# Reordering startup loads, weight splitting, norms and GQA head preparation so that the engines overlap more

A Trainium2 kernel in raw Bass, reviewed for correctness before it was run.

## The reference

~~~python
import jax, jax.numpy as jnp
from jax import lax
import numpy as np
D_MODEL = 1024
BATCH = 1
SEQ = 256
DEPTH = 2
GRID_W = 64
NA_HEADS = 16
NA_HEAD_DIM = D_MODEL // NA_HEADS
WIN_H = 8
WIN_W = 16
GQA_Q_HEADS = 16
GQA_KV_HEADS = 4
GQA_HEAD_DIM = D_MODEL // GQA_Q_HEADS
ROPE_THETA = 10000.0
Q_BLOCK = 128
D_FF = D_MODEL * 7 // 2
N_EXPERTS = 8
TOP_K = 2
EPS = 1e-6
N_EVEN = (DEPTH + 1) // 2
N_ODD = DEPTH // 2
kernel_name = "hybrid_natten_axial_gqa_moe_encoder"
def rmsnorm(x, g):
    xf = x.astype(jnp.float32)
    y = xf * lax.rsqrt(jnp.mean(xf * xf, axis=-1, keepdims=True) + EPS)
    return (y * g.astype(jnp.float32)).astype(x.dtype)
def rope_1d(x, pos):
    half = x.shape[-1] // 2
    freqs = ROPE_THETA ** (-jnp.arange(half, dtype=jnp.float32) / half)
    ang = pos.astype(jnp.float32)[:, None] * freqs[None, :]
    cos = jnp.cos(ang)[:, None, :]
    sin = jnp.sin(ang)[:, None, :]
    xf = x.astype(jnp.float32)
    x1, x2 = xf[..., :half], xf[..., half:]
    out = jnp.concatenate([x1 * cos - x2 * sin, x2 * cos + x1 * sin], axis=-1)
    return out.astype(x.dtype)
def axial_rope(x, row_pos, col_pos):
    half = x.shape[-1] // 2
    return jnp.concatenate([rope_1d(x[..., :half], row_pos),
                            rope_1d(x[..., half:], col_pos)], axis=-1)
def swiglu(h, w_gate, w_up, w_down):
    return (jax.nn.silu(h @ w_gate) * (h @ w_up)) @ w_down
def neighborhood_attention(h, w_qkv, rpb, w_o):
    B, S, D = h.shape
    rows = S // GRID_W
    kh = min(WIN_H, rows)
    qkv = (h @ w_qkv).reshape(B, rows, GRID_W, 3, NA_HEADS, NA_HEAD_DIM)
    q = qkv[..., 0, :, :] * (NA_HEAD_DIM ** -0.5)
    k = qkv[..., 1, :, :]
    v = qkv[..., 2, :, :]
    cols = jnp.arange(GRID_W)
    col_start = jnp.clip(cols - WIN_W // 2, 0, GRID_W - WIN_W)
    col_idx = col_start[:, None] + jnp.arange(WIN_W)[None, :]
    col_off = col_idx - cols[:, None] + (WIN_W - 1)
    def row_step(args):
        q_r, r = args
        rs = jnp.clip(r - kh // 2, 0, rows - kh)
        k_band = lax.dynamic_slice_in_dim(k, rs, kh, axis=1)
        v_band = lax.dynamic_slice_in_dim(v, rs, kh, axis=1)
        k_nb = k_band[:, :, col_idx]
        v_nb = v_band[:, :, col_idx]
        row_off = rs + jnp.arange(kh) - r + (WIN_H - 1)
        bias = rpb[:, row_off[None, :, None], col_off[:, None, :]]
        s = jnp.einsum('bqhd,biqjhd->bhqij', q_r, k_nb).astype(jnp.float32)
        s = s + bias.astype(jnp.float32)[None]
        p = jax.nn.softmax(s.reshape(B, NA_HEADS, GRID_W, kh * WIN_W), axis=-1)
        p = p.reshape(B, NA_HEADS, GRID_W, kh, WIN_W).astype(v.dtype)
        return jnp.einsum('bhqij,biqjhd->bqhd', p, v_nb)
    o = lax.map(row_step, (q.transpose(1, 0, 2, 3, 4), jnp.arange(rows)))
    o = o.transpose(1, 0, 2, 3, 4).reshape(B, S, NA_HEADS * NA_HEAD_DIM)
    return o @ w_o
def axial_gqa(h, w_qkv, q_g, k_g, w_o):
    B, S, D = h.shape
    nq = GQA_Q_HEADS * GQA_HEAD_DIM
    nkv = GQA_KV_HEADS * GQA_HEAD_DIM
    groups = GQA_Q_HEADS // GQA_KV_HEADS
    qkv = h @ w_qkv
    q = qkv[..., :nq].reshape(B, S, GQA_Q_HEADS, GQA_HEAD_DIM)
    k = qkv[..., nq:nq + nkv].reshape(B, S, GQA_KV_HEADS, GQA_HEAD_DIM)
    v = qkv[..., nq + nkv:].reshape(B, S, GQA_KV_HEADS, GQA_HEAD_DIM)
    q = rmsnorm(q, q_g)
    k = rmsnorm(k, k_g)
    t = jnp.arange(S)
    row_pos = t // GRID_W
    col_pos = t % GRID_W
    q = axial_rope(q, row_pos, col_pos) * (GQA_HEAD_DIM ** -0.5)
    k = axial_rope(k, row_pos, col_pos)
    nb = S // Q_BLOCK
    qb = q.reshape(B, nb, Q_BLOCK, GQA_KV_HEADS, groups, GQA_HEAD_DIM).transpose(1, 0, 2, 3, 4, 5)
    def block(q_blk):
        s = jnp.einsum('bqkgd,bskd->bkgqs', q_blk, k).astype(jnp.float32)
        p = jax.nn.softmax(s, axis=-1).astype(v.dtype)
        return jnp.einsum('bkgqs,bskd->bqkgd', p, v)
    o = lax.map(block, qb)
    o = o.transpose(1, 0, 2, 3, 4, 5).reshape(B, S, nq)
    return o @ w_o
def moe_swiglu(h, w_router, w_gate, w_up, w_down):
    B, S, D = h.shape
    ht = h.reshape(B * S, D)
    logits = (ht @ w_router).astype(jnp.float32)
    top_vals, top_idx = lax.top_k(logits, TOP_K)
    gates = jax.nn.softmax(top_vals, axis=-1)
    gate_full = jnp.sum(jax.nn.one_hot(top_idx, N_EXPERTS, dtype=jnp.float32) * gates[..., None], axis=1)
    y = jnp.zeros((B * S, D), jnp.float32)
    for e in range(N_EXPERTS):
        y = y + gate_full[:, e:e + 1] * swiglu(ht, w_gate[e], w_up[e], w_down[e]).astype(jnp.float32)
    return y.astype(h.dtype).reshape(B, S, D)
def setup_inputs(seed: int = 0) -> dict:
    key = jax.random.key(seed)
    ks = jax.random.split(key, 16)
    f32 = jnp.float32
    D = D_MODEL
    nq = GQA_Q_HEADS * GQA_HEAD_DIM
    nkv = GQA_KV_HEADS * GQA_HEAD_DIM
    def w(k, shape, fan_in):
        return jax.random.normal(k, shape, f32) * (fan_in ** -0.5)
    return {
        "x": jax.random.normal(ks[0], (BATCH, SEQ, D), f32),
        "norm_g": 1.0 + 0.05 * jax.random.normal(ks[1], (DEPTH, 4, D), f32),
        "na_w_qkv": w(ks[2], (N_EVEN, D, 3 * NA_HEADS * NA_HEAD_DIM), D),
        "na_rpb": 0.02 * jax.random.normal(ks[3], (N_EVEN, NA_HEADS, 2 * WIN_H - 1, 2 * WIN_W - 1), f32),
        "na_w_o": w(ks[4], (N_EVEN, NA_HEADS * NA_HEAD_DIM, D), NA_HEADS * NA_HEAD_DIM),
        "gqa_w_qkv": w(ks[5], (N_ODD, D, nq + 2 * nkv), D),
        "gqa_q_norm": 1.0 + 0.05 * jax.random.normal(ks[6], (N_ODD, GQA_HEAD_DIM), f32),
        "gqa_k_norm": 1.0 + 0.05 * jax.random.normal(ks[7], (N_ODD, GQA_HEAD_DIM), f32),
        "gqa_w_o": w(ks[8], (N_ODD, nq, D), nq),
        "ffn_w_gate": w(ks[9], (N_EVEN, D, D_FF), D),
        "ffn_w_up": w(ks[10], (N_EVEN, D, D_FF), D),
        "ffn_w_down": w(ks[11], (N_EVEN, D_FF, D), D_FF),
        "moe_w_router": w(ks[12], (N_ODD, D, N_EXPERTS), D),
        "moe_w_gate": w(ks[13], (N_ODD, N_EXPERTS, D, D_FF), D),
        "moe_w_up": w(ks[14], (N_ODD, N_EXPERTS, D, D_FF), D),
        "moe_w_down": w(ks[15], (N_ODD, N_EXPERTS, D_FF, D), D_FF),
    }
def reference(x, norm_g, na_w_qkv, na_rpb, na_w_o, gqa_w_qkv, gqa_q_norm, gqa_k_norm, gqa_w_o,
              ffn_w_gate, ffn_w_up, ffn_w_down, moe_w_router, moe_w_gate, moe_w_up, moe_w_down):
    h = x
    for i in range(DEPTH):
        j = i // 2
        a = rmsnorm(h, norm_g[i, 0])
        if i % 2 == 0:
            a = neighborhood_attention(a, na_w_qkv[j], na_rpb[j], na_w_o[j])
        else:
            a = axial_gqa(a, gqa_w_qkv[j], gqa_q_norm[j], gqa_k_norm[j], gqa_w_o[j])
        h = h + rmsnorm(a, norm_g[i, 1])
        f = rmsnorm(h, norm_g[i, 2])
        if i % 2 == 0:
            f = swiglu(f, ffn_w_gate[j], ffn_w_up[j], ffn_w_down[j])
        else:
            f = moe_swiglu(f, moe_w_router[j], moe_w_gate[j], moe_w_up[j], moe_w_down[j])
        h = h + rmsnorm(f, norm_g[i, 3])
    return h
_drawn_inputs = setup_inputs
def setup_inputs(seed=0):
    import zlib
    import numpy as np
    out = dict(_drawn_inputs(seed))
    spreads = {}
    factors = {}
    for name, (base, spread) in spreads.items():
        noise = np.random.default_rng([zlib.crc32(name.encode()), seed]).standard_normal(out[name].shape)
        drawn = base * np.exp(spread * noise) if base else spread * noise
        out[name] = __import__('jax').numpy.asarray(drawn.astype(out[name].dtype))
    for name, factor in factors.items():
        out[name] = (out[name] * factor).astype(out[name].dtype)
    return out
~~~

## The kernel before

This version passed the check below.

Parts that the change does not touch are left out, as marked.

~~~python
from contextlib import ExitStack
import numpy as np
import concourse.bass as bass
from concourse import mybir
F32 = mybir.dt.float32
F32R = mybir.dt.float32r
I32 = mybir.dt.int32
ACT = mybir.ActivationFunctionType
ALU = mybir.AluOpType
AX = mybir.AxisListType
P = 128
D = 1024
SEQ = 256
T = SEQ // P
KC = D // P
GRID_W = 64
ROWS = SEQ // GRID_W
HEADS = 16
HD = 64
KV_HEADS = 4
WIN_H, WIN_W = 8, 16
RPB_H, RPB_W = 2 * WIN_H - 1, 2 * WIN_W - 1
D_FF = D * 7 // 2
E = 8
TOP_K = 2
EPS = 1e-6
NQ = HEADS * HD
NKV = KV_HEADS * HD
QKV1 = NQ + 2 * NKV
NORM_HEADS = HEADS + KV_HEADS
MASKED = -1e30
COLS = 512
PK = 4
RAW = 6
SPLIT = 3
STEPS = D_FF // COLS
FFN_PIECES = 6 * STEPS
Q0 = 0
O0 = Q0 + 2 * (3 * D // COLS)
F0 = O0 + 2 * (D // COLS)
Q1 = F0 + FFN_PIECES
O1 = Q1 + 2 * (QKV1 // COLS)
J0 = O1 + 2 * (D // COLS)
JOB_COLS = E + 1
C_IDENT, C_BEFORE, C_ONES, C_IOTA = 0, P, 2 * P, 3 * P
C_TRI = C_IOTA + SEQ
C_COS = C_TRI + E * E
C_SIN = C_COS + T * HD
C_ALL = C_SIN + T * HD
# ... lines 50 to 70 left out
def encoder_kernel(nc, x, norm_g, na_w_qkv, na_rpb, na_w_o, gqa_w_qkv, gqa_q_norm, gqa_k_norm, gqa_w_o,
# ... lines 72 to 74 left out
    with ctx:
        def sb(name, shape, dt=F32, scope=None):
            return (scope or ctx).enter_context(nc.sbuf_tensor(name, shape, dt))
        def sem(name):
            return ctx.enter_context(nc.semaphore(name))
# ... lines 80 to 136 left out
        ffn.enter_context(nc.sbuf_tensor("under_fT", [P, KC, SEQ], F32))
# ... lines 138 to 153 left out
        ffn.close()
        ps = ctx.enter_context(nc.psum_tensor("ps", [P, 8, COLS], F32))
        landed = [sem(f"piece_landed_{i}") for i in range(RAW)]
        hi_ready, lo_ready, piece_used = sem("hi_ready"), sem("lo_ready"), sem("piece_used")
        x_in, cst_in, gain_in = [sem("x_in_0"), sem("x_in_1")], sem("cst_in"), [sem("gain_in_0"), sem("gain_in_1")]
        bias_in, bias_masked, qk_gain_in, wr_in = sem("bias_in"), sem("bias_masked"), sem("qk_gain_in"), sem("wr_in")
        gain_used = sem("gain_used")
        sumsq_ready, meansq_ready, std_ready = sem("sumsq_ready"), sem("meansq_ready"), sem("std_ready")
        nrm_ready, nrm_turned, act_hi_ready, act_ready = (
            sem("nrm_ready"), sem("nrm_turned"), sem("act_hi_ready"), sem("act_ready"))
        h_ready, tile0_done, scaled_ready = sem("h_ready"), sem("tile0_done"), sem("scaled_ready")
        dve_chain = sem("dve_chain")
        qkv_kept = [sem("qkv0_kept"), sem("qkv1_kept")]
        att = [{n: sem(f"{n}_{i}") for n in (
            "scores_ready", "biased", "max_ready", "exp_ready", "probs_ready", "probs_turned", "pT_ready",
            "o_ready", "o_hi_ready", "o_split")} for i in range(2)]
        heads_squared, heads_ms, heads_std, heads_ready, heads_turned, heads_kept = (
            sem("heads_squared"), sem("heads_ms"), sem("heads_std"), sem("heads_ready"), sem("heads_turned"),
            sem("heads_kept"))
        f0 = {n: sem(f"ffn_{n}") for n in ("silu", "hid", "turned", "hT_hi", "hT")}
        fj = {n: sem(f"job_{n}") for n in ("silu", "hid", "turned", "hT_hi", "hT")}
        tok_hi_ready, tok_ready, fT_ready, logits_ready = (
# ... lines 176 to 224 left out
        PRODUCTS = {1: (O0, 0, F0), 3: (Q1 - 2, 4, Q1), 5: (O1, 0, J0)}
        TURN_BANK = {0: 0, 2: 4, 4: 0, 6: 4}
        SUMS = {(0, 0, 0): 1, (0, 1, 0): 2, (7, 0, 0): 21, (7, 1, 0): 22}
        ROOTS = {(0, 0): 1, (0, 1): 2, (7, 0): 15, (7, 1): 16}
# ... lines 229 to 244 left out
        def _(sp):
            def load(n, src, job=0):
                if not isinstance(n, int) or n >= RAW or not isinstance(job, int):
                    sp.wait_ge(lo_ready, job * FFN_PIECES + n - RAW + 1)
                sp.dma_start(raw[:, n % RAW, :, :], src).then_inc(landed[n % RAW], 16)
            def load_expert(job, expert):
                pieces = swiglu_pieces(moe_w_gate[0, expert], moe_w_up[0, expert], moe_w_down[0, expert])
# ... lines 252 to 264 left out
        def _(pool):
            def load_gain(k):
                if k >= 2:
                    pool.wait_ge(gain_used, k - 1)
                g = norm_g[k // 4, k % 4:k % 4 + 1, :]
                pool.dma_start(gain[:, k % 2, :], g.to_broadcast([P, D])).then_inc(gain_in[k % 2], 16)
            pool.dma_start(cst[:], consts).then_inc(cst_in, 16)
            load_gain(0)
            load_gain(1)
            for a in range(2):
                for i in range(ROWS + 2):
                    src = bass.AP(na_rpb.tensor, (WIN_H - ROWS + 1 - a + i) * RPB_W + WIN_W - GRID_W,
                                  [[1, GRID_W], [RPB_H * RPB_W, HEADS], [1, GRID_W]])
                    pool.dma_start(bias[a * GRID_W:(a + 1) * GRID_W, :, i, :], src).then_inc(bias_in, 16)
            pool.wait_ge(bias_in, 2 * (ROWS + 2) * 16)
            edge = GRID_W - WIN_W
            for a in range(2):
                b = bias[a * GRID_W:(a + 1) * GRID_W].rearrange("p h i k -> p (h i) k")
                rows = HEADS * (ROWS + 2)
                pool.affine_select(out=b[:, :, 0:edge], in_=b[:, :, 0:edge], compare_op=ALU.is_ge, fill=MASKED,
                                   base=WIN_W // 2 - GRID_W + 1, pattern=[[0, rows], [1, edge]],
                                   channel_multiplier=1
                                   ).then_inc(bias_masked, 1)
                pool.wait_ge(bias_masked, 2 * a + 1)
                pool.affine_select(out=b[:, :, WIN_W:], in_=b[:, :, WIN_W:], compare_op=ALU.is_ge, fill=MASKED,
                                   base=WIN_W // 2 - 1 - WIN_W + GRID_W - 1, pattern=[[0, rows], [-1, edge]],
                                   channel_multiplier=-1).then_inc(bias_masked, 1)
            for k in range(2, 5):
                load_gain(k)
            for i, g in enumerate((gqa_q_norm, gqa_k_norm)):
                pool.dma_start(qk_gain[:, i, :], g.to_broadcast([P, HD])).then_inc(qk_gain_in, 16)
            for k in range(5, 8):
                load_gain(k)
            pool.dma_start(wr[:], moe_w_router[0].rearrange("(b p) e -> p b e", p=P)).then_inc(wr_in, 16)
        @block.scalar
        def _(act):
            split_at = [0]
            def split_until(end, job=None):
                for n in range(split_at[0], end):
                    base = 0 if job is None else job
                    act.wait_ge(landed[n % RAW], (base * (FFN_PIECES // RAW) + n // RAW + 1) * 16)
                    if n >= SPLIT:
                        act.wait_ge(piece_used, base * FFN_PIECES + n - SPLIT + 1)
                    act.activation(w_hi[:, n % SPLIT], raw[:, n % RAW], ACT.Copy).then_inc(hi_ready, 1)
                split_at[0] = end
            def root(k, t):
                act.wait_ge(meansq_ready, ROOTS[k, t])
                act.activation(std[:, t:t + 1], meansq[:, t:t + 1], ACT.Sqrt).then_inc(std_ready, 1)
            def free_junk(k, t, j):
                if SUMS[k, t, j] > 1:
# ... lines 315 to 322 left out
            def square_product(k, t, j):
# ... lines 324 to 326 left out
                act.activation(junk[:, 0:COLS], ps[:, PRODUCTS[k][1] + 2 * t + j, :], ACT.Square,
                               accum_out=sumsq[:, t, j:j + 1]).then_inc(sumsq_ready, 1)
            def keep_turned(k, t):
                act.wait_ge(nrm_turned, T * (k // 2) + t + 1)
                bank = TURN_BANK[k] + 2 * t
                act.activation(act_hi[:, :, t * P:(t + 1) * P],
                               ps[:, bank:bank + 2, :].rearrange("p b (c n) -> p (b c) n", c=4), ACT.Copy
                               ).then_inc(act_hi_ready, 1)
            def norms(k):
                after = PRODUCTS[k][2]
                act.preload_act_table(ACT.Sqrt)
                square_product(k, 0, 0)
                if k != 3:
                    square_product(k, 1, 0)
                    split_until(after + 1)
                square_product(k, 0, 1)
                root(k, 0)
                square_h(k + 1, 0)
                root(k + 1, 0)
                if k == 3:
                    split_until(after + 1)
                    square_product(k, 1, 0)
                square_product(k, 1, 1)
                root(k, 1)
                if k != 5:
                    keep_turned(k + 1, 0)
                split_until(after + 2)
                square_h(k + 1, 1)
                root(k + 1, 1)
                split_until(after + SPLIT)
                if k != 5:
                    keep_turned(k + 1, 1)
            def attention(i):
                s = att[i]
                units = 2 * HEADS // 4
                for u in range(units + 3):
                    if u >= 3:
                        act.wait_ge(s["o_ready"], u - 2)
                        dst, src = outputs(i, u - 3, act_hi)
                        act.activation(dst, src, ACT.Copy).then_inc(s["o_hi_ready"], 1)
                    if u < units:
                        act.wait_ge(s["max_ready"], u + 1)
                        if i == 1 and u >= 2:
                            act.wait_ge(s["probs_turned"], u - 1)
                        for q in range(4):
                            src = sc[:, u % 2, q, :] if i == 0 else ps[:, 2 * (u % 2) + q // 2,
                                                                      (q % 2) * SEQ:(q % 2 + 1) * SEQ]
                            last = act.activation(sc[:, u % 2, q, :], src, ACT.Exp, bias=nmax[:, u % 2, q:q + 1],
                                                  accum_out=psums[:, u % 2, q:q + 1])
                        last.then_inc(s["exp_ready"], 1)
                    if 1 <= u <= units:
# ... lines 378 to 380 left out
                        act.activation(pT[:, (u - 1) % 2].rearrange("p a n -> p (a n)"),
                                       ps[:, 4:6, :].rearrange("p b n -> p (b n)"), ACT.Copy
                                       ).then_inc(s["pT_ready"], 1)
            def swiglu_both_tiles(base, s_of, job=None):
                pieces, steps = (0, 0) if job is None else (job * FFN_PIECES, job * STEPS)
                for s in range(STEPS):
                    last = first_piece(s) + 3
                    split_until(base + last + 3, job)
                    act.wait_ge(piece_used, pieces + (base + last + 1))
                    act.activation(sil[:], ps[:, 0:4:2, :], ACT.Silu).then_inc(s_of["silu"], 1)
                    if s > 0:
                        split_until(base + min(last + 4, FFN_PIECES), job)
                    act.wait_ge(s_of["turned"], steps + s + 1)
                    act.activation(hT_hi[:, s % 2], ps[:, 0:4:2, :], ACT.Copy).then_inc(s_of["hT_hi"], 1)
                split_until(base + FFN_PIECES, job)
            for t in range(T):
                square_h(0, t)
                root(0, t)
            split_until(SPLIT)
            for t in range(T):
                keep_turned(0, t)
            for j in range(6):
                split_until(min(Q0 + 2 * j + 2 + 2, O0))
                act.wait_ge(piece_used, Q0 + 2 * j + 2)
                b = 4 * (j % 2)
                if j < 4:
                    chunks = slice(4 * (j % 2), 4 * (j % 2) + 4)
                    if j < 2:
                        act.activation(qT[:, chunks, :].rearrange("p b (r c) -> p b r c", c=GRID_W),
                                       rows_of(ps[:, b:b + 4, 0:SEQ]), ACT.Copy, scale=HD ** -0.5
                                       ).then_inc(qkv_kept[0], 1)
                    else:
                        act.activation(kT[:, chunks, :], ps[:, b:b + 4, 0:SEQ], ACT.Copy).then_inc(qkv_kept[0], 1)
                else:
                    act.activation(v0[:, :, (j - 4) * COLS:(j - 3) * COLS], ps[:, b:b + 2, :], ACT.Copy
                                   ).then_inc(qkv_kept[0], 1)
            act.preload_act_table(ACT.Exp)
            split_until(O0 + SPLIT)
            attention(0)
            split_until(F0)
            norms(1)
            act.preload_act_table(ACT.Silu)
            swiglu_both_tiles(F0, f0)
            split_until(Q1)
            norms(3)
            for j in range(3):
                heads = KV_HEADS if j == 0 else 8
                split_until(min(Q1 + 2 * j + 4, O1 + 2))
                act.wait_ge(piece_used, Q1 + 2 * j + 2)
                act.activation(rot_b[:, :, 0:heads * HD], ps[:, 2 * j:2 * j + 2, 0:heads * HD], ACT.Square
                               ).then_inc(heads_squared, 1)
                c0 = qkv1_columns[j]
                act.activation(qkv[:, :, c0:c0 + COLS], ps[:, 2 * j:2 * j + 2, :], ACT.Copy).then_inc(qkv_kept[1], 1)
                act.wait_ge(heads_ms, j + 1)
                act.activation(head_std[:, j, :, 0:heads], head_ms[:, j, :, 0:heads], ACT.Sqrt).then_inc(heads_std, 1)
                act.wait_ge(heads_turned, j + 1)
                src = ps[:, 6:8, :].rearrange("p t (c n) -> p c t n", c=4)
                dst = kT[:, 0:KV_HEADS, :] if j == 0 else qT[:, 4 * (j - 1):4 * j, :]
                act.activation(dst.rearrange("p c (t n) -> p c t n", t=T), src, ACT.Copy).then_inc(heads_kept, 1)
            act.preload_act_table(ACT.Exp)
            split_until(O1 + SPLIT)
            attention(1)
            split_until(J0)
            norms(5)
            act.preload_act_table(ACT.Exp)
            for t in range(T):
                act.wait_ge(nrm_turned, T * 3 + t + 1)
                act.activation(fT[:, :, t * P:(t + 1) * P],
                               ps[:, 4 + 2 * t:6 + 2 * t, :].rearrange("p b (c n) -> p (b c) n", c=4), ACT.Copy
                               ).then_inc(fT_ready, 1)
            for t in range(T):
                act.activation(tok_hi[:, t, :], nrm[:, t, :], ACT.Copy).then_inc(tok_hi_ready, 1)
            act.wait_ge(logits_kept, 1)
            for t in range(T):
                act.activation(gate[:, t, :], logit[:, t, :], ACT.Exp, bias=r1[:, t:t + 1]).then_inc(logits_exp, 1)
            act.preload_act_table(ACT.Silu)
            def keep_gathered(j, bank=6):
                act.wait_ge(gathered, j + 1)
                act.activation(slots(act_hi, 0), gathered_in(bank), ACT.Copy).then_inc(x_hi_ready, 1)
            def start_job(j):
                split_at[0] = J0 + SPLIT if isinstance(j, int) else J0
# ... lines 462 to 467 left out
            def narrow_job(j):
# ... lines 469 to 471 left out
                for s in range(STEPS):
# ... lines 473 to 476 left out
                    act.wait_ge(fj["turned"], j * STEPS + s + 1)
                    act.activation(hT_hi[:, 0, 0, :], ps[:, 2 * (s % 2), :], ACT.Copy).then_inc(fj["hT_hi"], 1)
                keep_gathered(j + 1)
                act.wait_ge(piece_used, j * FFN_PIECES + (J0 + FFN_PIECES))
                act.activation(y_sb[:], ps[:, 4:6, :].rearrange("p b n -> p (b n)"), ACT.Copy).then_inc(y_kept, 1)
            def wide_job(j):
                start_job(j)
# ... lines 484 to 486 left out
                act.wait_ge(gathered2, j + 1)
                act.activation(slots(act_hi, 1), gathered_in(6), ACT.Copy).then_inc(x2_hi_ready, 1)
                swiglu_both_tiles(J0, fj, j)
                keep_gathered(j + 1, 1)
                act.wait_ge(piece_used, j * FFN_PIECES + (J0 + FFN_PIECES))
                act.activation(y_sb[:], ps[:, 4:6, :].rearrange("p b n -> p (b n)"), ACT.Copy)
                act.activation(y_sb2[:], ps[:, 6:8, :].rearrange("p b n -> p (b n)"), ACT.Copy).then_inc(y_kept, 1)
            keep_gathered(0)
            act.wait_ge(wide_ready, 1)
# ... lines 496 to 505 left out
        def _(dve):
            split_at = [0]
            links = [0]
            def link(ins):
                links[0] += 1
                ins.then_inc(dve_chain, 1)
                dve.wait_ge(dve_chain, links[0])
            def split_until(end, job=None):
                for n in range(split_at[0], end):
                    base = 0 if job is None else job
# ... lines 516 to 518 left out
                split_at[0] = end
            def mean_square(k, t, first_half=None):
                dve.wait_ge(sumsq_ready, SUMS[k, t, 0 if first_half is None else 1])
                if first_half is None:
                    ins = dve.tensor_scalar(meansq[:, t:t + 1], sumsq[:, t, 0:1], 1.0 / D, EPS, ALU.mult, ALU.add)
# ... lines 524 to 530 left out
            def normalise(k, t):
                inverse(k, t)
                dve.scalar_tensor_tensor(nrm[:, t, :], h[:, t, :], rstd[:, t:t + 1], gain[:, 0, :],
                                         ALU.mult, ALU.mult).then_inc(nrm_ready, 1)
            def keep_turned(k, t):
                dve.wait_ge(act_hi_ready, T * (k // 2) + t + 1)
                bank = TURN_BANK[k] + 2 * t
# ... lines 538 to 540 left out
            def norms(k):
                n, bank, after = PRODUCTS[k]
                def scale(t, j):
                    dve.wait_ge(sumsq_ready, SUMS[k, t, j])
                    cols = slice(j * COLS, (j + 1) * COLS)
                    dve.tensor_tensor(nrm[:, t, cols], ps[:, bank + 2 * t + j, :], gain[:, 1, cols], ALU.mult
                                      ).then_inc(scaled_ready, 1)
                    if j == 0:
                        link(dve.tensor_scalar(part[:, t:t + 1], sumsq[:, t, 0:1], 1.0 / D, EPS, ALU.mult, ALU.add))
                def add(t):
                    mean_square(k, t, part[:, t:t + 1])
                    scale(t, 1)
                    inverse(k, t)
                    done = 2 * T if t == 1 else 2 if k == 3 else 3
                    dve.wait_ge(scaled_ready, 2 * T * (k // 2) + done)
                    dve.scalar_tensor_tensor(h[:, t, :], nrm[:, t, :], rstd[:, t:t + 1], h[:, t, :],
                                             ALU.mult, ALU.add).then_inc(h_ready, 1)
                    dve.wait_ge(h_ready, T * (k // 2) + t + 1)
                dve.wait_ge(gain_in[1], 16 * (k // 2 + 1))
                dve.wait_ge(gain_in[0], 16 * ((k + 1) // 2 + 1))
                scale(0, 0)
                if k != 3:
                    scale(1, 0)
                    split_until(after + 1)
                add(0)
                mean_square(k + 1, 0)
                normalise(k + 1, 0)
                if k == 3:
                    split_until(after + 1)
                    scale(1, 0)
                add(1)
                if k != 5:
                    keep_turned(k + 1, 0)
                split_until(after + 2)
                mean_square(k + 1, 1)
                normalise(k + 1, 1)
                dve.wait_ge(nrm_ready, T * ((k + 1) // 2 + 1))
                dve.sem_inc(gain_used, 2)
                split_until(after + SPLIT)
                if k != 5:
                    keep_turned(k + 1, 1)
            def attention(i):
                s = att[i]
                units = 2 * HEADS // 4
                for u in range(units + 3):
                    if u < units:
                        a, t = u // 2, u % 2
                        dve.wait_ge(s["scores_ready"], u + 1)
                        banks = ps[:, 2 * (u % 2):2 * (u % 2) + 2, :]
                        if i == 0:
                            if u >= 2:
                                dve.wait_ge(s["probs_turned"], u - 1)
                            for q in range(4):
                                par, b = q // 2, q % 2
                                link_max = dve.tensor_tensor_reduce(
                                    sc[:, u % 2, q, :], banks[:, par, b * SEQ:(b + 1) * SEQ],
                                    bias[:, 4 * a + par + 2 * b, 2 - 2 * t:6 - 2 * t, :].rearrange("p i n -> p (i n)"),
                                    1.0, -3e38, ALU.add, ALU.max, pmax[:, u % 2, q:q + 1])
                            link_max.then_inc(s["biased"], 1)
                            dve.wait_ge(s["biased"], u + 1)
                            dve.tensor_scalar(nmax[:, u % 2, :], pmax[:, u % 2, :], -1.0, None, ALU.mult
                                              ).then_inc(s["max_ready"], 1)
                        else:
                            dve.tensor_reduce(nmax[:, u % 2, :], banks.rearrange("p b (c n) -> p (b c) n", c=2),
                                              AX.X, ALU.max, negate=True).then_inc(s["max_ready"], 1)
                    if 1 <= u <= units:
                        half = (u - 1) % 2
                        dve.wait_ge(s["exp_ready"], u)
                        link(dve.reciprocal(rsums[:, half, :], psums[:, half, :]))
                        for q in range(4):
                            last = dve.tensor_scalar(sc[:, half, q, :], sc[:, half, q, :], rsums[:, half, q:q + 1],
                                                     None, ALU.mult)
                        last.then_inc(s["probs_ready"], 1)
                    if u >= 3:
                        dve.wait_ge(s["o_hi_ready"], u - 2)
                        lo, src = outputs(i, u - 3, act_lo)
                        hi, _ = outputs(i, u - 3, act_hi.bitcast(F32))
                        dve.tensor_tensor(lo, src, hi, ALU.subtract).then_inc(s["o_split"], 1)
            def head_tables():
                dve.wait_ge(qk_gain_in, 32)
                for g, scale in enumerate((HD ** -0.5, 1.0)):
                    for t in range(T):
                        cos = cst[:, C_COS + t * HD:C_COS + (t + 1) * HD]
                        sin = cst[:, C_SIN + t * HD:C_SIN + (t + 1) * HD].rearrange("p (a b f) -> p a b f", a=2, b=2)
                        swapped = qk_sin[:, g, t, :].rearrange("p (a b f) -> p a b f", a=2, b=2)
                        other = qk_gain[:, g, :].rearrange("p (a b f) -> p a b f", a=2, b=2)
# ... lines 627 to 631 left out
            def rotate_heads(j):
                n = KV_HEADS if j == 0 else 8
                g = 1 if j == 0 else 0
                c0 = qkv1_columns[j]
# ... lines 636 to 662 left out
                last.then_inc(heads_ready, 1)
            def swiglu_both_tiles(base, s_of, job=None):
                steps = 0 if job is None else job * STEPS
                for s in range(STEPS):
# ... lines 667 to 670 left out
                    if s > 0:
                        split_until(base + min(last + 4, FFN_PIECES), job)
                    if s == STEPS - 1 and job is not None:
                        build_pick(job + 1, pick2_turned)
                    dve.wait_ge(s_of["hT_hi"], steps + s + 1)
                    dve.tensor_tensor(hT_lo[:, s % 2], ps[:, 0:4:2, :], hT_hi[:, s % 2].bitcast(F32), ALU.subtract
                                      ).then_inc(s_of["hT"], 1)
                split_until(base + FFN_PIECES, job)
            dve.wait_ge(gain_in[0], 16)
            for t in range(T):
                mean_square(0, t)
                normalise(0, t)
            dve.wait_ge(nrm_ready, T)
            dve.sem_inc(gain_used, 1)
            split_until(SPLIT)
            for t in range(T):
                keep_turned(0, t)
            split_until(O0 + SPLIT)
            dve.wait_ge(bias_masked, 4)
            attention(0)
            split_until(F0)
            norms(1)
            swiglu_both_tiles(F0, f0)
            norms(3)
            head_tables()
            for j in range(3):
                split_until(min(Q1 + 2 * j + 4, O1 + 2))
                rotate_heads(j)
            split_until(O1 + SPLIT)
            attention(1)
            split_until(J0)
            norms(5)
            dve.wait_ge(logits_ready, 1)
            link(dve.tensor_copy(logit[:], ps[:, 0, 0:T * E].rearrange("p (t e) -> p t e", t=T)))
            dve.tensor_reduce(r1[:, 0:T], logit[:], AX.X, ALU.max, negate=True).then_inc(logits_kept, 1)
            tri = cst[:, C_TRI:C_TRI + E * E]
            lj = logit[:].unsqueeze(2).to_broadcast([P, T, E, E])
            le = logit[:].unsqueeze(3).to_broadcast([P, T, E, E])
            dve.tensor_tensor(pair[:], lj, le, ALU.is_gt)
            link(dve.tensor_tensor(pair2[:], lj, le, ALU.is_equal))
            link(dve.tensor_tensor(pair2[:].rearrange("p t e j -> p t (e j)"), pair2[:].rearrange("p t e j -> p t (e j)"),
                                   tri.unsqueeze(1).to_broadcast([P, T, E * E]), ALU.mult))
            link(dve.tensor_tensor(pair[:], pair[:], pair2[:], ALU.add))
            link(dve.tensor_reduce(prod8[:], pair[:], AX.X, ALU.add))
            dve.tensor_scalar(chosen[:], prod8[:], float(TOP_K), None, ALU.is_lt).then_inc(chosen_ready, 1)
            dve.wait_ge(chosen_ready, 1)
            dve.wait_ge(logits_exp, T)
# ... lines 718 to 723 left out
            link(dve.scalar_tensor_tensor(pos[:], ps[:, 1, 0:T * E].rearrange("p (t e) -> p t e", t=T), 1.0,
                                          chosen[:], ALU.add, ALU.mult))
            dve.tensor_scalar(wide[:], ps[:, 1, T * E:(T + 1) * E], float(P), None, ALU.is_gt).then_inc(wide_ready, 1)
            dve.tensor_scalar(job_pos[:, :, 0:E], pos[:], -1.0, None, ALU.add)
            dve.memset(job_pos[:, :, E:JOB_COLS], -1.0)
            link(dve.memset(job_gate[:, :, E:JOB_COLS], 0.0))
            def one_hot(first_slot, ready):
                iota = cst[:, C_IOTA + first_slot:C_IOTA + first_slot + P]
                for t in range(T):
                    dve.tensor_scalar(pick[:, t, :], iota, cur[:, 0, t:t + 1], None, ALU.is_equal
                                      ).then_inc(ready, 1)
                    dve.tensor_scalar(pick_g[:, t, :], iota, cur[:, 0, t:t + 1], cur[:, 1, t:t + 1],
                                      ALU.is_equal, ALU.mult).then_inc(ready, 1)
            def build_pick(j, used=None):
                if used is not None:
                    dve.wait_ge(used, j)
# ... lines 740 to 748 left out
            def add_outputs(j):
                dve.wait_ge(scattered, j + 1)
                for t, b in enumerate((4, 2)):
                    dve.tensor_tensor(nrm[:, t, :], nrm[:, t, :],
                                      ps[:, b:b + 2, :].rearrange("p b n -> p (b n)"), ALU.add).then_inc(y_added, 1)
            def start_job(j):
                first = isinstance(j, int)
# ... lines 756 to 799 left out
            add_outputs(E - 1)
            dve.wait_ge(gain_in[1], 16 * 4)
            for t in range(T):
                mean_square(7, t)
                inverse(7, t)
                link(dve.scalar_tensor_tensor(nrm[:, t, :], nrm[:, t, :], rstd[:, t:t + 1], gain[:, 1, :],
                                              ALU.mult, ALU.mult))
                dve.tensor_tensor(h[:, t, :], h[:, t, :], nrm[:, t, :], ALU.add).then_inc(h_ready, 1)
        @block.tensor
        def _(pe):
            def product(out, hi, lo, slot, b, start, stop):
                wh, wl = w_hi[:, slot, b, :], w_lo[:, slot, b, :]
                pe.matmul(out, hi, wh, start=start, stop=False)
                pe.matmul(out, hi, wl, start=False, stop=False)
                return pe.matmul(out, lo, wh, start=False, stop=stop)
            def take(n, job=None):
                pe.wait_ge(lo_ready, (0 if job is None else job * FFN_PIECES) + n + 1)
            def turn_norm(k, t):
                if k == 0 and t == 0:
                    pe.wait_ge(cst_in, 16)
                pe.wait_ge(nrm_ready, T * (k // 2) + t + 1)
                for c in range(KC):
                    ins = pe.transpose(ps[:, TURN_BANK[k] + 2 * t + c // 4, (c % 4) * P:(c % 4 + 1) * P],
                                       nrm[:, t, c * P:(c + 1) * P], ident)
                ins.then_inc(nrm_turned, 1)
            def token_blocks(n, half, t, bank):
                for b in range(PK):
                    c = PK * half + b
                    tok = slice(t * P, (t + 1) * P)
                    last = product(ps[:, bank, :], act_hi[:, c, tok], act_lo[:, c, tok], n % SPLIT, b,
                                   c == 0, c == KC - 1)
                return last
            def two_pieces(n, banks, job=None):
                for half in range(2):
                    take(n + half, job)
# ... lines 835 to 850 left out
            def output_product(n):
                two_pieces(n, lambda t: 2 * t)
                for t in range(T):
                    for half in range(2):
                        if t == 0:
                            take(n + 2 + half)
                        last = token_blocks(n + 2 + half, half, t, 2 * t + 1)
                        if t == 1:
                            last.then_inc(piece_used, 1)
                    if t == 0:
                        last.then_inc(tile0_done, 1)
            def attention(i, kv_chunk, value):
                s = att[i]
                units = 2 * HEADS // 4
                def scores(u):
                    a, t = u // 2, u % 2
                    if u >= 2:
                        pe.wait_ge(s["biased"] if i == 0 else s["exp_ready"], u - 1)
                    for b in range(2):
                        for par in range(2):
                            head = 4 * a + 2 * b + par
                            rows = slice(par * HD, (par + 1) * HD)
                            last = pe.matmul(ps[:, 2 * (u % 2) + par, b * SEQ:(b + 1) * SEQ],
                                             qT[rows, head // 2, t * P:(t + 1) * P],
                                             kT[rows, kv_chunk(head), :], start=True, stop=True)
                    last.then_inc(s["scores_ready"], 1)
                scores(0)
                for u in range(units + 2):
                    if u + 1 < units:
                        scores(u + 1)
                    if 1 <= u <= units:
                        pe.wait_ge(s["probs_ready"], u)
                        if u >= 2:
                            pe.wait_ge(s["pT_ready"], u - 1)
                        for q in range(4):
# ... lines 886 to 903 left out
            def down_blocks(n, s, half, buf, t, bank):
# ... lines 905 to 908 left out
                return last
            def swiglu_both_tiles(base, s_of, first_gate, first_up, job=None):
                steps = 0 if job is None else job * STEPS
                for s in range(STEPS):
# ... lines 913 to 963 left out
            for t in range(T):
                for half in range(2):
# ... lines 966 to 969 left out
                    last.then_inc(tile0_done if t == 0 else piece_used, 1)
            def turn_heads(j):
                pe.wait_ge(heads_ready, j + 1)
                if j > 0:
                    pe.wait_ge(heads_kept, j)
                for t in range(T):
                    for c in range(4):
                        if j == 0:
                            src = kdup[:, t, c].rearrange("p a d -> p (a d)")
                        else:
                            src = qkv[:, t, qkv1_columns[j] + c * P:qkv1_columns[j] + (c + 1) * P]
                        last = pe.transpose(ps[:, 6 + t, c * P:(c + 1) * P], src, ident)
                last.then_inc(heads_turned, 1)
            two_pieces_turning(Q1, lambda t: t, 4)
            two_pieces(Q1 + 2, lambda t: 2 + t)
            turn_heads(0)
            two_pieces(Q1 + 4, lambda t: 4 + t)
            turn_heads(1)
            turn_heads(2)
            pe.wait_ge(heads_kept, 3)
            v_at = NQ + NKV
            attention(1, lambda head: head // 4,
                      lambda c, head: qkv[:, c, v_at + (head // 4) * HD:v_at + (head // 4 + 1) * HD])
            pe.wait_ge(att[1]["o_split"], 8)
            output_product(O1)
            for t in range(T):
                turn_norm(6, t)
            pe.wait_ge(wr_in, 16)
            pe.wait_ge(fT_ready, T)
# ... lines 999 to 1064 left out
            def wide_job(j):
# ... lines 1066 to 1077 left out
                pe.wait_ge(x_ready, j + 1)
                swiglu_both_tiles(J0, fj, first_gate, lambda: pe.wait_ge(pick2T_ready, j + 1), j)
                pe.wait_ge(fj["hT"], j * STEPS + STEPS)
                gather(j + 1, (1, 3))
# ... lines 1082 to 1103 left out
_INS = ["x", "norm_g", "na_w_qkv", "na_rpb", "na_w_o", "gqa_w_qkv", "gqa_q_norm", "gqa_k_norm", "gqa_w_o",
        "ffn_w_gate", "ffn_w_up", "ffn_w_down", "moe_w_router", "moe_w_gate", "moe_w_up", "moe_w_down"]
def kernel(**inputs):
# ... lines 1107 to 1110 left out
    for name in _INS:
        a = np.ascontiguousarray(inputs[name])
        arrays[f"in_{name}"] = a
        args.append(nc.dram_tensor(f"in_{name}", a.shape, mybir.dt.from_np(a.dtype), kind="ExternalInput").ap())
    arrays["in_consts"] = constants()
    args.append(nc.dram_tensor("in_consts", (P, C_ALL), F32, kind="ExternalInput").ap())
    args.append(nc.dram_tensor("out_0", (1, SEQ, D), F32, kind="ExternalOutput").ap())
# ... lines 1118 to 1121 left out
~~~

## The change

The change shortens the stretches in which one engine idles for another. The identity matrix is loaded alone and early, and the remaining constants follow once the bias masks are done. The weight splits for each output projection are spread over the attention units, and turned tiles are kept while the second root is still pending. In the GQA layer, ScalarE squares and copies the next projection before it collects the previous turned heads, and the last group of heads is turned inside the attention loop.

~~~diff
--- before.py
+++ after.py
@@ -32,8 +32,9 @@
 COLS = 512
 PK = 4
 RAW = 6
 SPLIT = 3
+SPLIT_UNIT = 3
 STEPS = D_FF // COLS
 FFN_PIECES = 6 * STEPS
 Q0 = 0
 O0 = Q0 + 2 * (3 * D // COLS)
@@ -156,9 +157,9 @@
         landed = [sem(f"piece_landed_{i}") for i in range(RAW)]
         hi_ready, lo_ready, piece_used = sem("hi_ready"), sem("lo_ready"), sem("piece_used")
         x_in, cst_in, gain_in = [sem("x_in_0"), sem("x_in_1")], sem("cst_in"), [sem("gain_in_0"), sem("gain_in_1")]
         bias_in, bias_masked, qk_gain_in, wr_in = sem("bias_in"), sem("bias_masked"), sem("qk_gain_in"), sem("wr_in")
-        gain_used = sem("gain_used")
+        ident_in, gain_used = sem("ident_in"), sem("gain_used")
         sumsq_ready, meansq_ready, std_ready = sem("sumsq_ready"), sem("meansq_ready"), sem("std_ready")
         nrm_ready, nrm_turned, act_hi_ready, act_ready = (
             sem("nrm_ready"), sem("nrm_turned"), sem("act_hi_ready"), sem("act_ready"))
         h_ready, tile0_done, scaled_ready = sem("h_ready"), sem("tile0_done"), sem("scaled_ready")
@@ -267,10 +268,10 @@
                 if k >= 2:
                     pool.wait_ge(gain_used, k - 1)
                 g = norm_g[k // 4, k % 4:k % 4 + 1, :]
                 pool.dma_start(gain[:, k % 2, :], g.to_broadcast([P, D])).then_inc(gain_in[k % 2], 16)
-            pool.dma_start(cst[:], consts).then_inc(cst_in, 16)
             load_gain(0)
+            pool.dma_start(cst[:, C_IDENT:C_IDENT + P], consts[:, C_IDENT:C_IDENT + P]).then_inc(ident_in, 16)
             load_gain(1)
             for a in range(2):
                 for i in range(ROWS + 2):
                     src = bass.AP(na_rpb.tensor, (WIN_H - ROWS + 1 - a + i) * RPB_W + WIN_W - GRID_W,
@@ -288,8 +289,9 @@
                 pool.wait_ge(bias_masked, 2 * a + 1)
                 pool.affine_select(out=b[:, :, WIN_W:], in_=b[:, :, WIN_W:], compare_op=ALU.is_ge, fill=MASKED,
                                    base=WIN_W // 2 - 1 - WIN_W + GRID_W - 1, pattern=[[0, rows], [-1, edge]],
                                    channel_multiplier=-1).then_inc(bias_masked, 1)
+            pool.dma_start(cst[:, P:], consts[:, P:]).then_inc(cst_in, 16)
             for k in range(2, 5):
                 load_gain(k)
             for i, g in enumerate((gqa_q_norm, gqa_k_norm)):
                 pool.dma_start(qk_gain[:, i, :], g.to_broadcast([P, HD])).then_inc(qk_gain_in, 16)
@@ -334,8 +336,10 @@
                                ).then_inc(act_hi_ready, 1)
             def norms(k):
                 after = PRODUCTS[k][2]
                 act.preload_act_table(ACT.Sqrt)
+                if k == 3:
+                    split_until(after + 1)
                 square_product(k, 0, 0)
                 if k != 3:
                     square_product(k, 1, 0)
                     split_until(after + 1)
@@ -343,24 +347,24 @@
                 root(k, 0)
                 square_h(k + 1, 0)
                 root(k + 1, 0)
                 if k == 3:
-                    split_until(after + 1)
                     square_product(k, 1, 0)
                 square_product(k, 1, 1)
-                root(k, 1)
                 if k != 5:
                     keep_turned(k + 1, 0)
+                root(k, 1)
                 split_until(after + 2)
                 square_h(k + 1, 1)
                 root(k + 1, 1)
                 split_until(after + SPLIT)
                 if k != 5:
                     keep_turned(k + 1, 1)
-            def attention(i):
+            def attention(i, following):
                 s = att[i]
                 units = 2 * HEADS // 4
                 for u in range(units + 3):
+                    split_until(max(following, min(following + u - SPLIT_UNIT, following + SPLIT)))
                     if u >= 3:
                         act.wait_ge(s["o_ready"], u - 2)
                         dst, src = outputs(i, u - 3, act_hi)
                         act.activation(dst, src, ACT.Copy).then_inc(s["o_hi_ready"], 1)
@@ -392,14 +396,15 @@
                         split_until(base + min(last + 4, FFN_PIECES), job)
                     act.wait_ge(s_of["turned"], steps + s + 1)
                     act.activation(hT_hi[:, s % 2], ps[:, 0:4:2, :], ACT.Copy).then_inc(s_of["hT_hi"], 1)
                 split_until(base + FFN_PIECES, job)
+            act.preload_act_table(ACT.Sqrt)
             for t in range(T):
                 square_h(0, t)
                 root(0, t)
-            split_until(SPLIT)
             for t in range(T):
                 keep_turned(0, t)
+                split_until(t + 1)
             for j in range(6):
                 split_until(min(Q0 + 2 * j + 2 + 2, O0))
                 act.wait_ge(piece_used, Q0 + 2 * j + 2)
                 b = 4 * (j % 2)
@@ -414,33 +419,35 @@
                 else:
                     act.activation(v0[:, :, (j - 4) * COLS:(j - 3) * COLS], ps[:, b:b + 2, :], ACT.Copy
                                    ).then_inc(qkv_kept[0], 1)
             act.preload_act_table(ACT.Exp)
-            split_until(O0 + SPLIT)
-            attention(0)
+            attention(0, O0)
             split_until(F0)
             norms(1)
             act.preload_act_table(ACT.Silu)
             swiglu_both_tiles(F0, f0)
             split_until(Q1)
             norms(3)
+            def keep_heads(j):
+                act.wait_ge(heads_turned, j + 1)
+                src = ps[:, 6:8, :].rearrange("p t (c n) -> p c t n", c=4)
+                dst = kT[:, 0:KV_HEADS, :] if j == 0 else qT[:, 4 * (j - 1):4 * j, :]
+                act.activation(dst.rearrange("p c (t n) -> p c t n", t=T), src, ACT.Copy).then_inc(heads_kept, 1)
             for j in range(3):
                 heads = KV_HEADS if j == 0 else 8
-                split_until(min(Q1 + 2 * j + 4, O1 + 2))
+                split_until(min(Q1 + 2 * j + 4, O1))
                 act.wait_ge(piece_used, Q1 + 2 * j + 2)
                 act.activation(rot_b[:, :, 0:heads * HD], ps[:, 2 * j:2 * j + 2, 0:heads * HD], ACT.Square
                                ).then_inc(heads_squared, 1)
                 c0 = qkv1_columns[j]
                 act.activation(qkv[:, :, c0:c0 + COLS], ps[:, 2 * j:2 * j + 2, :], ACT.Copy).then_inc(qkv_kept[1], 1)
+                if j > 0:
+                    keep_heads(j - 1)
                 act.wait_ge(heads_ms, j + 1)
                 act.activation(head_std[:, j, :, 0:heads], head_ms[:, j, :, 0:heads], ACT.Sqrt).then_inc(heads_std, 1)
-                act.wait_ge(heads_turned, j + 1)
-                src = ps[:, 6:8, :].rearrange("p t (c n) -> p c t n", c=4)
-                dst = kT[:, 0:KV_HEADS, :] if j == 0 else qT[:, 4 * (j - 1):4 * j, :]
-                act.activation(dst.rearrange("p c (t n) -> p c t n", t=T), src, ACT.Copy).then_inc(heads_kept, 1)
             act.preload_act_table(ACT.Exp)
-            split_until(O1 + SPLIT)
-            attention(1)
+            keep_heads(2)
+            attention(1, O1)
             split_until(J0)
             norms(5)
             act.preload_act_table(ACT.Exp)
             for t in range(T):
@@ -546,44 +553,45 @@
                     dve.tensor_tensor(nrm[:, t, cols], ps[:, bank + 2 * t + j, :], gain[:, 1, cols], ALU.mult
                                       ).then_inc(scaled_ready, 1)
                     if j == 0:
                         link(dve.tensor_scalar(part[:, t:t + 1], sumsq[:, t, 0:1], 1.0 / D, EPS, ALU.mult, ALU.add))
-                def add(t):
+                def add(t, beside=lambda: None):
                     mean_square(k, t, part[:, t:t + 1])
                     scale(t, 1)
+                    beside()
                     inverse(k, t)
                     done = 2 * T if t == 1 else 2 if k == 3 else 3
                     dve.wait_ge(scaled_ready, 2 * T * (k // 2) + done)
                     dve.scalar_tensor_tensor(h[:, t, :], nrm[:, t, :], rstd[:, t:t + 1], h[:, t, :],
                                              ALU.mult, ALU.add).then_inc(h_ready, 1)
                     dve.wait_ge(h_ready, T * (k // 2) + t + 1)
                 dve.wait_ge(gain_in[1], 16 * (k // 2 + 1))
                 dve.wait_ge(gain_in[0], 16 * ((k + 1) // 2 + 1))
+                if k == 3:
+                    split_until(after + 1)
                 scale(0, 0)
                 if k != 3:
                     scale(1, 0)
                     split_until(after + 1)
                 add(0)
                 mean_square(k + 1, 0)
                 normalise(k + 1, 0)
                 if k == 3:
-                    split_until(after + 1)
                     scale(1, 0)
-                add(1)
-                if k != 5:
-                    keep_turned(k + 1, 0)
+                add(1, lambda: k != 5 and keep_turned(k + 1, 0))
                 split_until(after + 2)
                 mean_square(k + 1, 1)
                 normalise(k + 1, 1)
                 dve.wait_ge(nrm_ready, T * ((k + 1) // 2 + 1))
                 dve.sem_inc(gain_used, 2)
                 split_until(after + SPLIT)
                 if k != 5:
                     keep_turned(k + 1, 1)
-            def attention(i):
+            def attention(i, following):
                 s = att[i]
                 units = 2 * HEADS // 4
                 for u in range(units + 3):
+                    split_until(max(following, min(following + u - SPLIT_UNIT, following + SPLIT)))
                     if u < units:
                         a, t = u // 2, u % 2
                         dve.wait_ge(s["scores_ready"], u + 1)
                         banks = ps[:, 2 * (u % 2):2 * (u % 2) + 2, :]
@@ -616,8 +624,9 @@
                         lo, src = outputs(i, u - 3, act_lo)
                         hi, _ = outputs(i, u - 3, act_hi.bitcast(F32))
                         dve.tensor_tensor(lo, src, hi, ALU.subtract).then_inc(s["o_split"], 1)
             def head_tables():
+                dve.wait_ge(cst_in, 16)
                 dve.wait_ge(qk_gain_in, 32)
                 for g, scale in enumerate((HD ** -0.5, 1.0)):
                     for t in range(T):
                         cos = cst[:, C_COS + t * HD:C_COS + (t + 1) * HD]
@@ -675,30 +684,30 @@
                     dve.wait_ge(s_of["hT_hi"], steps + s + 1)
                     dve.tensor_tensor(hT_lo[:, s % 2], ps[:, 0:4:2, :], hT_hi[:, s % 2].bitcast(F32), ALU.subtract
                                       ).then_inc(s_of["hT"], 1)
                 split_until(base + FFN_PIECES, job)
-            dve.wait_ge(gain_in[0], 16)
             for t in range(T):
                 mean_square(0, t)
+                if t == 0:
+                    dve.wait_ge(gain_in[0], 16)
                 normalise(0, t)
             dve.wait_ge(nrm_ready, T)
             dve.sem_inc(gain_used, 1)
-            split_until(SPLIT)
             for t in range(T):
                 keep_turned(0, t)
-            split_until(O0 + SPLIT)
+                split_until(t + 1)
+            split_until(O0)
             dve.wait_ge(bias_masked, 4)
-            attention(0)
+            attention(0, O0)
             split_until(F0)
             norms(1)
             swiglu_both_tiles(F0, f0)
             norms(3)
             head_tables()
             for j in range(3):
-                split_until(min(Q1 + 2 * j + 4, O1 + 2))
+                split_until(min(Q1 + 2 * j + 4, O1))
                 rotate_heads(j)
-            split_until(O1 + SPLIT)
-            attention(1)
+            attention(1, O1)
             split_until(J0)
             norms(5)
             dve.wait_ge(logits_ready, 1)
             link(dve.tensor_copy(logit[:], ps[:, 0, 0:T * E].rearrange("p (t e) -> p t e", t=T)))
@@ -815,9 +824,9 @@
             def take(n, job=None):
                 pe.wait_ge(lo_ready, (0 if job is None else job * FFN_PIECES) + n + 1)
             def turn_norm(k, t):
                 if k == 0 and t == 0:
-                    pe.wait_ge(cst_in, 16)
+                    pe.wait_ge(ident_in, 16)
                 pe.wait_ge(nrm_ready, T * (k // 2) + t + 1)
                 for c in range(KC):
                     ins = pe.transpose(ps[:, TURN_BANK[k] + 2 * t + c // 4, (c % 4) * P:(c % 4 + 1) * P],
                                        nrm[:, t, c * P:(c + 1) * P], ident)
@@ -858,9 +867,9 @@
                         if t == 1:
                             last.then_inc(piece_used, 1)
                     if t == 0:
                         last.then_inc(tile0_done, 1)
-            def attention(i, kv_chunk, value):
+            def attention(i, kv_chunk, value, beside=lambda: None):
                 s = att[i]
                 units = 2 * HEADS // 4
                 def scores(u):
                     a, t = u // 2, u % 2
@@ -875,8 +884,10 @@
                                              kT[rows, kv_chunk(head), :], start=True, stop=True)
                     last.then_inc(s["scores_ready"], 1)
                 scores(0)
                 for u in range(units + 2):
+                    if u == 1:
+                        beside()
                     if u + 1 < units:
                         scores(u + 1)
                     if 1 <= u <= units:
                         pe.wait_ge(s["probs_ready"], u)
@@ -984,13 +995,16 @@
             two_pieces(Q1 + 2, lambda t: 2 + t)
             turn_heads(0)
             two_pieces(Q1 + 4, lambda t: 4 + t)
             turn_heads(1)
-            turn_heads(2)
-            pe.wait_ge(heads_kept, 3)
+            pe.wait_ge(heads_kept, 2)
+            def last_heads():
+                turn_heads(2)
+                pe.wait_ge(heads_kept, 3)
             v_at = NQ + NKV
             attention(1, lambda head: head // 4,
-                      lambda c, head: qkv[:, c, v_at + (head // 4) * HD:v_at + (head // 4 + 1) * HD])
+                      lambda c, head: qkv[:, c, v_at + (head // 4) * HD:v_at + (head // 4 + 1) * HD],
+                      last_heads)
             pe.wait_ge(att[1]["o_split"], 8)
             output_product(O1)
             for t in range(T):
                 turn_norm(6, t)
~~~

## The check

The check is the build for the chip, then a run in the instruction-level simulator with its race detector on. The run must end, and the outputs must be finite and agree with the reference within bounds. The ways it can end:

A. it passes
B. a data race: two accesses to the same memory (SBUF, PSUM or DRAM) that nothing orders, a PSUM bank conflict among them
C. a semaphore race: a wait that different increments can meet, or an increment or clear that is not ordered with a wait and can change what the wait sees
D. deadlock or hang: instructions wait on each other for ever, whether the build finds the cycle, the simulator stops, or the run times out
E. NaN or inf turns up in an output or on the way
F. wrong values: finite, but they differ from the reference by more than the check allows
G. a read of memory that was never written or still holds another tile's data, or an access out of bounds
H. the build refuses the kernel: no space, an operand or instruction that the hardware rules do not allow, or a check of the builder such as low-precision accumulation
I. the chip stops the program with an error

## The review, before the run

**Constants.** `turn_norm(0, 0)` now waits `ident_in`, which covers every later transpose. DVE waits `cst_in` in `head_tables()`, before any cosine, triangle or iota read. PE no longer waits `cst_in`. Its later matmuls on the BEFORE/ONES columns must consume `chosen`, whose semaphore DVE raises after that wait, so the order is transitive. Safe, though that PE code is not shown.

**Splits inside attention.** With `SPLIT_UNIT = 3`, trips u = 4, 5, 6 split `following`, +1 and +2, and u runs to 10, so all three are done. ACT needs `piece_used` up to `following`, which the QKV products have already met. DVE's trip u waits for ACT's start of trip u, as `o_hi_ready` already required. ACT's trip 3 needs only DVE and PE work from trips up to 3. No cycle.

**Norms.** `SUMS` and `ROOTS` keep their order, because neither sumsq nor meansq increments were permuted. ACT now runs `keep_turned(k+1, 0)` before `root(k, 1)`, and DVE likewise runs it before `inverse(k, 1)`. PE's turn needs only the `nrm_ready` raised before `add(1)`. At k = 3, piece Q1 needs `piece_used` ≥ Q1−2, true before the final down products. `scale(1, 1)` is issued before DVE's `keep_turned`, and tile 0's next products avoid tile 1's banks. Safe.

**Startup.** Pieces 0 and 1 are split after each kept tile. QKV0's first product uses banks 0–3, the same banks as the turns, so both tiles should be turned first.

**Late head turn.** `scores(0)` and `scores(1)` use qT chunks 0 and 1, complete at `heads_kept` ≥ 2. `last_heads` runs before `scores(2)`, before the probability transposes in banks 4–5, and before the attention products at u = 2. Banks 6–7 are protected by `heads_kept` 3. ACT calls `keep_heads(2)` before `attention(1)`, so no deadlock.

**GQA scratch: least trusted.** ACT writes squares with `act.activation(rot_b[:, :, 0:heads * HD], ..., ACT.Square)`. There is a single `rot_b`, with no index for j, while `head_ms` and `head_std` do carry j. DVE's `rotate_heads(j)` reduces it to `head_ms`. By its name, it is then reused as a rotation temporary (the sine half) until `heads_ready`.

Previously ACT ended trip j with `act.wait_ge(heads_turned, j + 1)`. PE raises that after `pe.wait_ge(heads_ready, j + 1)`, so Square j+1 came after all of `rotate_heads(j)`.

Now `keep_heads(j - 1)` comes after Square and Copy j. What remains before Square 1:
- `heads_ms` ≥ 1 proves only that the reduction finished.
- `piece_used` ≥ Q1+4 needs pieces through Q1+3. DVE splits those in `split_until(Q1 + 4)`, before `rotate_heads(0)`.
- ACT's splits of Q1+4 and Q1+5 need `piece_used` Q1+2 and Q1+3 plus landed data, none of which follows the rotation.

So Square 1 may write columns 0:512 of `rot_b` while DVE is using 0:256 for the K heads.

Trip 2 repeats it. `piece_used` ≥ Q1+6 needs DVE's split of Q1+5, which follows `rotate_heads(0)` but precedes `rotate_heads(1)`. `keep_heads(0)` proves only rotation 0, and `heads_ms` ≥ 2 only the second reduction. Square 2 and rotation 1 share all 512 columns unordered.

The rotation body is not shown. The change would be safe only if DVE never touched `rot_b` after raising `heads_ms`, which the name makes unlikely. The detector should report this as unordered SBUF access between ACT and DVE.

Shapes, dtypes and numerics are otherwise unchanged.

A 0.15, B 0.72, C 0.02, D 0.04, E 0.01, F 0.03, G 0.01, H 0.01, I 0.01

Forecast: B

## The result

The version failed with a data race.

~~~text
RaceCondition: Single-core race (core 0)
WRITE(rot_b) without proper synchronization with prior op READ(rot_b) which is DVE instruction #264, but this WRITE is only synchronized with DVE instructions through #258.
Prior Instruction I-2480 : DVE TensorTensor wait:S[dve_chain]>=36 out=[dt.float32@rot_a_set:[[1024, 128], [512, 2], [1, 256]]] in=[dt.float32@rot_a_set:[[1024, 128], [512, 2], [1, 256]], dt.float32@rot_b_set:[[1024, 128], [512, 2], [1, 256]]] op=AluOpType.add  update:S[dve_chain]++1
Current Instruction I-911 : ACT Activation wait:S[piece_used]>=62 out=[dt.float32@rot_b_set:[[1024, 128], [1, 1024]]] in=[dt.float32@ps_set+1024:[[4096, 128], [1, 1024]], 0, 1, 0] func=ActivationFunctionType.Square  update:S[heads_squared]++1
~~~

## The repair

A later version passed the same check. Against the failing version:

~~~diff
--- before.py
+++ after.py
@@ -430,18 +430,20 @@
             def keep_heads(j):
                 act.wait_ge(heads_turned, j + 1)
                 src = ps[:, 6:8, :].rearrange("p t (c n) -> p c t n", c=4)
                 dst = kT[:, 0:KV_HEADS, :] if j == 0 else qT[:, 4 * (j - 1):4 * j, :]
                 act.activation(dst.rearrange("p c (t n) -> p c t n", t=T), src, ACT.Copy).then_inc(heads_kept, 1)
             for j in range(3):
                 heads = KV_HEADS if j == 0 else 8
                 split_until(min(Q1 + 2 * j + 4, O1))
                 act.wait_ge(piece_used, Q1 + 2 * j + 2)
+                if j > 0:
+                    act.wait_ge(heads_ready, j)
                 act.activation(rot_b[:, :, 0:heads * HD], ps[:, 2 * j:2 * j + 2, 0:heads * HD], ACT.Square
                                ).then_inc(heads_squared, 1)
                 c0 = qkv1_columns[j]
                 act.activation(qkv[:, :, c0:c0 + COLS], ps[:, 2 * j:2 * j + 2, :], ACT.Copy).then_inc(qkv_kept[1], 1)
                 if j > 0:
                     keep_heads(j - 1)
                 act.wait_ge(heads_ms, j + 1)
                 act.activation(head_std[:, j, :, 0:heads], head_ms[:, j, :, 0:heads], ACT.Sqrt).then_inc(heads_std, 1)
             act.preload_act_table(ACT.Exp)
~~~

## Why

**The collision.** The write is ACT's

`act.activation(rot_b[:, :, 0:heads * HD], ps[:, 2 * j:2 * j + 2, 0:heads * HD], ACT.Square`

The message gives the trip. `STEPS` is 3584 / 512 = 7, so `FFN_PIECES` is 42, `O0` is 12, `F0` is 16 and `Q1` is 58. `act.wait_ge(piece_used, Q1 + 2 * j + 2)` is `>=62` only for j = 1. The input offset `ps_set+1024` is bank 2, which is `2 * j` for the same j. With 8 heads the write covers 2 × 512 = 1024 elements, all of `rot_b`.

The prior read is a DVE `TensorTensor` add into `rot_a`, with `rot_b` as second input over `[512, 2], [1, 256]`. 256 columns is 4 heads × 64, so this is `rotate_heads(0)`, the K heads. `rot_b` first holds the squares and then serves as an operand of the rotation.

**The lost order.** Before the change, ACT ended trip j with `act.wait_ge(heads_turned, j + 1)`. PE raises `heads_turned` in `turn_heads(j)`, after `pe.wait_ge(heads_ready, j + 1)`. DVE raises `heads_ready` at the end of `rotate_heads(j)` with `last.then_inc(heads_ready, 1)`. Square 1 therefore followed the whole of rotation 0, though no line shown says that this wait guarded `rot_b`.

The change moved that wait into `keep_heads(j - 1)`, which runs after Square j and Copy j. Two facts about DVE remain ahead of Square 1:
- `act.wait_ge(heads_ms, j + 1)` in trip 0, which covers the mean squares of rotation 0 only.
- `piece_used` ≥ 62, which rests on DVE's split of pieces through 61. DVE does that before `rotate_heads(0)`.

Neither reaches the later add. The message says the same: ordered through DVE #258, while the read is #264.

**The repair.** The two added lines are

`if j > 0:`
`act.wait_ge(heads_ready, j)`

They stand directly before the Square. Trip 1 waits for rotation 0 and trip 2 for rotation 1, each through the increment that ends the rotation. This is a real order and cures the fault; it does not merely quiet the detector.

It adds no cycle: the repaired run ended. The waits inside `rotate_heads` are mostly left out, but the ACT signals of trip j−1 that rotation j−1 would need, `heads_squared`, `qkv_kept` and `heads_std`, all stand earlier in ACT's program. ACT still need not wait for PE's turn of group j−1 before Square j, so part of the intended overlap survives.

**What had no part in it.** The repair leaves everything else in the change as it was: the early identity load, the splits inside attention, the reordered norms and the late last turn. The repaired version passed with all of them.

**Not settled.** Most of `rotate_heads` is left out, so which instruction is #258 is not shown; the one that raises `heads_ms` is a likely guess. The tool stopped at trip 1. By the same reading, Square 2 against rotation 1 is unordered too, since ACT has then proved only `heads_ms` ≥ 2 and rotation 0; that is not run on its own. DVE's own later writes to `rot_b` are probably exposed as well, which no message shows.

## On a chip

Yes, if the timing allows it: Square 1 could overwrite `rot_b` while DVE is still adding it into the rotated K heads, which would give wrong keys with no error. The Trainium skill's page "Trainium Architecture — The Big Picture" says that engines run independently and that unsynchronised access to the same memory is a real hazard; how often the two would overlap on a chip is not shown.

## The review in hindsight

The review was right, in both the letter and the place. The deciding step was to ask what the moved wait had protected: "Previously ACT ended trip j with" the `heads_turned` wait, so Square j+1 came after all of `rotate_heads(j)`. It then listed what still stood before Square 1 and found that `heads_ms` and `piece_used` both stop short of the rotation. Its column ranges, 0:512 against 0:256, are those of the message.

The second use of `rot_b` was inferred from its name, because that body is left out, and the review said so; the tool's `TensorTensor` with `rot_b_set` as an input confirms it.

One paragraph is weaker than the rest. On startup the review ends with "both tiles should be turned first" and quotes no line that orders it. The repaired version passed with that part unchanged, so nothing came of it.

## What to carry to other kernels

When a wait is moved later to gain overlap, list every buffer that it protected, including scratch that its line never names. For each instruction that now runs ahead of the wait, find another semaphore raised after the last use of the buffer by the other engine. A semaphore raised midway, as `heads_ms` is, covers only the work up to that point. A scratch tensor with no trip index, beside others that carry one, is the first place to look.
